# A change to a kernel

A Trainium2 kernel in raw Bass. Each change is traced through the code before it is run; then its result is given, and at the end why.

## The inputs

From the reference program:

~~~python
D_MODEL = 2048
BATCH = 1
SEQ = 256
DEPTH = 1
DEC_BATCH = 8
DEC_SEQ = 4
PAST_LEN = 2048
PAGE_SIZE = 128
A_HEADS = 8
A_DK = 128
A_DV = 128
A_KEY_WIDTH = A_HEADS * A_DK
A_WIDTH = A_HEADS * A_DV
HGRN_CHUNK = 64
B_HEADS = 16
B_KV_HEADS = 4
B_GROUP = B_HEADS // B_KV_HEADS
B_HD = 64
B_WIDTH = B_HEADS * B_HD
B_KV_WIDTH = B_KV_HEADS * B_HD
WINDOW = 128
ATTN_SCALE = 1.0 / math.sqrt(B_HD)
NEG_LOGIT = -1e30
LB_FLOOR = 1e-20
N_BUCKETS = 32
MAX_DISTANCE = 128
MIX_WIDTH = A_WIDTH + B_WIDTH
SPLIT_POINTS = (A_KEY_WIDTH,
                2 * A_KEY_WIDTH,
                2 * A_KEY_WIDTH + A_WIDTH,
                2 * A_KEY_WIDTH + 2 * A_WIDTH,
                2 * A_KEY_WIDTH + 2 * A_WIDTH + B_WIDTH,
                2 * A_KEY_WIDTH + 2 * A_WIDTH + B_WIDTH + B_KV_WIDTH)
IN_WIDTH = 2 * A_KEY_WIDTH + 2 * A_WIDTH + B_WIDTH + 2 * B_KV_WIDTH
D_FF = ((8 * D_MODEL // 3 + 255) // 256) * 256
RMS_EPS = 1e-6
_drawn_inputs = setup_inputs
def setup_inputs(seed: int = 0) -> dict:
    key = jax.random.key(seed)
    ks = jax.random.split(key, 20)
    w = min(WINDOW, PAST_LEN)
    def nrm(k, shape, scale):
        return scale * jax.random.normal(k, shape, jnp.float32)
    return {
        'x_prompt': nrm(ks[0], (BATCH, SEQ, D_MODEL), 1.0),
        'x_sample': nrm(ks[1], (DEC_BATCH, DEC_SEQ, D_MODEL), 1.0),
        'cache_k': nrm(ks[2], (DEPTH, DEC_BATCH, w, B_KV_HEADS, B_HD), 1.0),
        'cache_v': nrm(ks[3], (DEPTH, DEC_BATCH, w, B_KV_HEADS, B_HD), 1.0),
        'state_hgrn': nrm(ks[4], (DEPTH, DEC_BATCH, A_HEADS, A_DK, A_DV), 0.5),
        'norm_mix': 1.0 + nrm(ks[5], (DEPTH, D_MODEL), 0.02),
        'w_in': nrm(ks[6], (DEPTH, D_MODEL, IN_WIDTH), D_MODEL ** -0.5),
        'lower_bounds': 1.0 + nrm(ks[7], (DEPTH, A_KEY_WIDTH), 0.1),
        'hgrn_norm': 1.0 + nrm(ks[8], (DEPTH, A_DV), 0.02),
        'q_norm': 1.0 + nrm(ks[9], (DEPTH, B_HD), 0.02),
        'k_norm': 1.0 + nrm(ks[10], (DEPTH, B_HD), 0.02),
        'attn_sinks': nrm(ks[11], (DEPTH, B_HEADS), 0.5),
        'rel_bias_table': nrm(ks[12], (N_BUCKETS, B_HEADS), 0.5),
        'w_out': nrm(ks[13], (DEPTH, MIX_WIDTH, D_MODEL), MIX_WIDTH ** -0.5),
        'norm_ffn': 1.0 + nrm(ks[14], (DEPTH, D_MODEL), 0.02),
        'w_gate': nrm(ks[15], (DEPTH, D_MODEL, D_FF), D_MODEL ** -0.5),
        'w_up': nrm(ks[16], (DEPTH, D_MODEL, D_FF), D_MODEL ** -0.5),
        'w_down': nrm(ks[17], (DEPTH, D_FF, D_MODEL), D_FF ** -0.5),
    }
def setup_inputs(seed=0):
    import zlib
    import numpy as np
    out = dict(_drawn_inputs(seed))
    spreads = {}
    factors = {'hgrn_norm': 6.212, 'q_norm': 26.227, 'attn_sinks': 82.73, 'norm_ffn': 4.018}
    for name, (base, spread) in spreads.items():
        noise = np.random.default_rng([zlib.crc32(name.encode()), seed]).standard_normal(out[name].shape)
        drawn = base * np.exp(spread * noise) if base else spread * noise
        out[name] = __import__('jax').numpy.asarray(drawn.astype(out[name].dtype))
    for name, factor in factors.items():
        out[name] = (out[name] * factor).astype(out[name].dtype)
    return out
~~~

## The kernel

This version passes the check below. Parts that the changes do not touch are left out, as marked.

~~~python
import math
from contextlib import ExitStack
import numpy as np
import concourse.bass as bass
from concourse import mybir
F32 = mybir.dt.float32
F32R = mybir.dt.float32r
U8 = mybir.dt.uint8
ALU = mybir.AluOpType
ACT = mybir.ActivationFunctionType
AX = mybir.AxisListType
P = 128
D = 2048
KD = D // P
TP = 256
NB, LB = 8, 4
TS = NB * LB
T = TP + TS
NTT = 3
AH = 8
BH, KVH, G, HD = 16, 4, 4, 64
WIN = 128
# ... lines 23 to 33 left out
FC = 4
# ... lines 35 to 47 left out
S_LV = 29
# ... lines 49 to 57 left out
LEVELS = [0, 1, 2, 4, 8, 16, 32, 64]
NG, HG = 2, 4
# ... lines 60 to 67 left out
def constants():
# ... lines 69 to 73 left out
    own = np.zeros((P, NB), np.float32)
# ... lines 75 to 89 left out
def layer_kernel(nc, x_prompt, x_sample, cache_k, cache_v, state_hgrn, norm_mix, w_in, lower_bounds, hgrn_norm,
# ... lines 91 to 101 left out
    with ExitStack() as ctx:
# ... lines 103 to 114 left out
        reg_qkf = sb("reg_qkf", [P, 3 * 8 * T])
        reg_g = sb("reg_g", [P, 8, T])
        reg_v = sb("reg_v", [P, 3072])
        reg_a = sb("reg_a", [P, 3072])
        reg_t = sb("reg_t", [P, 2016])
# ... lines 120 to 131 left out
        own = small[:, 256:264]
        xT = reg_x[:, :].rearrange("p (k t) -> p k t", k=KD)
        xtok = reg_qkf[:, 0:NTT * D].rearrange("p (j d) -> p j d", j=NTT)
        q_a = reg_qkf[:, 0:8 * T].rearrange("p (h t) -> p h t", h=AH)
        k_a = reg_qkf[:, 8 * T:16 * T].rearrange("p (h t) -> p h t", h=AH)
        f_a = reg_qkf[:, 16 * T:24 * T].rearrange("p (h t) -> p h t", h=AH)
# ... lines 138 to 148 left out
        NK = WIN + TS
# ... lines 150 to 174 left out
        a_cross = reg_a[:, 2048:3072].rearrange("p (h t) -> p h t", h=AH)
# ... lines 176 to 188 left out
        acc = [ctx.enter_context(nc.psum_tensor(f"acc{i}", [P, 512], F32)) for i in range(4)]
        mx = ctx.enter_context(nc.psum_tensor("mx", [P, 4, 512], F32))
        x_slot = [mx[:, i, 0:T] for i in range(4)] + [acc[1][:, 0:T], acc[2][:, 0:T]]
        sp_bank = [mx[:, 2, 0:256], mx[:, 3, 0:256], acc[2][:, 0:256], acc[3][:, 0:256]]
        x_in = [[sem(f"x_in{j}_{half}") for half in range(2 if j < 2 else 1)] for j in range(NTT)]
# ... lines 194 to 197 left out
        masks_in = sem("masks_in")
# ... lines 199 to 283 left out
        lv_done = sem("lv_done")
        lv_kept = sem("lv_kept")
        lv_next = sem("lv_next")
        at_zero = sem("at_zero")
# ... lines 288 to 366 left out
        def _(sp):
            sp.dma_start(small[:, :], c_small).then_inc(small_in, 16)
            for half in range(2):
                cols = slice(1024 * half, 1024 * half + 1024)
                for j in range(2):
                    sp.dma_start(xtok[:, j, cols], x_prompt[0, P * j:P * j + P, cols]).then_inc(x_in[j][half], 16)
                if half == 0:
                    sp.dma_start(xtok[0:TS, 2, :], x_sample.rearrange("b l d -> (b l) d")).then_inc(x_in[2][0], 16)
# ... lines 375 to 381 left out
            for s in range(S_O, S_FFN):
                half, m = divmod(s - S_O, 8)
# ... lines 384 to 395 left out
            def store_y(cols):
                for j in range(2):
                    sp.dma_start(y_prompt[0, P * j:P * j + P, cols], xtok[:, j, cols]).then_inc(y_out, 16)
                sp.dma_start(y_sample.rearrange("b l d -> (b l) d")[:, cols], xtok[0:TS, 2, cols]).then_inc(y_out, 16)
# ... lines 400 to 409 left out
        def _(pool):
# ... lines 411 to 419 left out
            pool.dma_start(masks[:, :], c_masks).then_inc(masks_in, 16)
            pool.wait_ge(ones_set, 1)
            nc.gpsimd.memset(table[32:33, :], NEG).then_inc(at_zero, 1)
            pool.wait_ge(at_zero, 1)
# ... lines 424 to 451 left out
            for n in range(2 * KVH):
# ... lines 453 to 455 left out
                cols = slice(0, 2 * WIN) if j else slice(WIN, 2 * WIN)
                width = 2 * WIN if j else WIN
                sc = scores[:, n % 2, :, cols]
                nc.gpsimd.tensor_tensor(sc, sc, st[:, n % 2, 4, :].unsqueeze(2).broadcast_to([P, G, width]),
                                        ALU.mult).then_inc(sc_probs, 1)
# ... lines 461 to 483 left out
            nc.gpsimd.memset(reg_a[:, :], 0.0).then_inc(at_zero, 1)
            nc.gpsimd.memset(a_s, 0.0).then_inc(at_zero, 1)
# ... lines 486 to 491 left out
            def store_state(u):
                pool.wait_ge(s0_new, HG * u + HG)
# ... lines 494 to 520 left out
            pool.wait_ge(ps_out, 16 * AH // 2)
# ... lines 522 to 534 left out
        def _(act):
# ... lines 536 to 569 left out
            def evacuate(s):
# ... lines 571 to 577 left out
                elif s < S_Q:
# ... lines 579 to 581 left out
                    nc.scalar.activation(f_a[:, h, :], f_a[:, h, :], ACT.Sigmoid).then_inc(f_sig, 1)
                elif s < S_I:
                    h = s - S_Q
                    act.wait_ge(z_made, AH + h + 1)
                    if h >= 2:
                        act.wait_ge(q_made, h - 1)
                    nc.scalar.activation(sig[:, h % 2, :], q_a[:, h, :], ACT.Sigmoid).then_inc(q_sig, 1)
                elif s < S_G:
# ... lines 590 to 595 left out
                    nc.scalar.activation(iT[:, h % 2, 0:TP], acc[bank_in(s)][:, 0:TP], ACT.Copy).then_inc(i_copied, 1)
                elif s < S_O:
                    h = s - S_G
                    act.wait_ge(z_made, 2 * AH + h + 1)
# ... lines 600 to 609 left out
            def token_major():
# ... lines 611 to 616 left out
                nc.scalar.activation(v_tok[0:TS, 2, :], mx[0:TS, 1, 0:256], ACT.Copy).then_inc(vk_tok, 1)
                nc.scalar.activation(k_tok[0:TS, 1, :], mx[0:TS, 1, 256:512], ACT.Copy).then_inc(vk_tok, 1)
            def exps(n):
                j = n % 2
                cols = slice(0, 2 * WIN) if j else slice(WIN, 2 * WIN)
# ... lines 622 to 642 left out
            def q_to_rows():
# ... lines 644 to 651 left out
                for n in range(2):
                    nc.scalar.activation(kT_cache[:, n, :, WIN:NK], kvT[:, 0:2, TP:T], ACT.Copy).then_inc(kn_copied, 1)
# ... lines 654 to 670 left out
            def s_out_copy():
# ... lines 672 to 677 left out
                nc.scalar.activation(mix_h[:, :, TP:T], s_out, ACT.Copy).then_inc(so_copied, 1)
# ... lines 679 to 689 left out
            def sampled_out_copy(g):
                act.wait_ge(o_t, g + 1)
                nc.scalar.activation(q_a[:, HG * g:HG * g + HG, TP:T],
                                     sp_bank[3][:, P:2 * P].rearrange("p (h t) -> p h t", h=HG), ACT.Copy).then_inc(sm_oc, 1)
            def prompt_out_copy(h):
                act.wait_ge(po_done, h + 1)
                nc.scalar.activation(q_a[:, h, 0:TP], mx[:, h % 2, 0:TP], ACT.Copy).then_inc(po_copied, 1)
# ... lines 697 to 705 left out
            def h_squares(heads):
                act.wait_ge(g_made, AH)
                act.wait_ge(po_copied, AH)
                act.wait_ge(sm_oc, NG)
                for h in heads:
                    if h >= 4:
                        act.wait_ge(h_ssq, 1)
                    nc.scalar.activation(h_sqs[:, h % 4, :], q_a[:, h, :], ACT.Square).then_inc(h_sq, 1)
            def h_high(heads):
                act.wait_ge(unit_done, S_O)
                for h in heads:
                    act.wait_ge(h_gated, h + 1)
                    nc.scalar.activation(act_h[:, h, :], q_a[:, h, :], ACT.Copy).then_inc(hh_done, 1)
# ... lines 719 to 727 left out
            for row, gain in ((R_Q, q_norm), (R_K, k_norm)):
                act.dma_start(param_rows[row:row + 1].rearrange("o (n d) -> o n d", n=2),
                              gain.unsqueeze(1).broadcast_to([1, 2, HD])).then_inc(params_in, 16)
# ... lines 731 to 835 left out
            nc.scalar.activation(xtok[0:TS, 2, 1536:1920], mx[0:TS, 2, 0:384], ACT.Copy).then_inc(yt_copied_a, 1)
# ... lines 837 to 840 left out
        def _(dve):
# ... lines 842 to 852 left out
            def mean_square(rows, ps, width, n):
                nc.vector.tensor_scalar(rows, ps, 1.0 / width, EPS, ALU.mult, ALU.add).then_inc(ms_done, 1)
# ... lines 855 to 904 left out
            def evacuate(s):
                ps = acc[bank_in(s)][:, 0:T]
# ... lines 907 to 919 left out
                nc.vector.tensor_tensor(dst, ps, rstd1[:, :], ALU.mult).then_inc(qkv_done if s < S_F else z_made, 1)
            def finish(s):
# ... lines 922 to 928 left out
                elif S_Q <= s < S_I:
                    h = s - S_Q
                    dve.wait_ge(q_sig, h + 1)
                    nc.vector.tensor_tensor(q_a[:, h, :], q_a[:, h, :], sig[:, h % 2, :], ALU.mult).then_inc(q_made, 1)
                elif S_G <= s < S_O:
                    h = s - S_G
                    dve.wait_ge(g_sig, h + 1)
                    nc.vector.tensor_tensor(reg_g[:, h, :], reg_g[:, h, :], sig[:, h % 2, :], ALU.mult)\
# ... lines 937 to 941 left out
            def qk_norm(turns):
                for n in turns:
# ... lines 944 to 947 left out
                    nc.vector.scalar_tensor_tensor(out=dst, in0=dst, scalar=g, in1=mx[:, n % 4, 0:T],
                                                   op0=ALU.mult, op1=ALU.mult).then_inc(qk_normed, 1)
            def softmax_front(n):
                k, j = divmod(n, 2)
                cols = slice(0, 2 * WIN) if j else slice(WIN, 2 * WIN)
                width = 2 * WIN if j else WIN
                sc = scores[:, n % 2, :, cols]
# ... lines 955 to 959 left out
                ps = mx[:, 0:2, :].rearrange("p a (b s) -> p (a b) s", b=2)[:, :, 0:width]
                nc.vector.tensor_tensor(sc, ps, bias_buf[k % 2][:, :, cols], ALU.add).then_inc(sc_biased, 1)
# ... lines 962 to 969 left out
                nc.vector.tensor_scalar(mneg, st[:, n % 2, 0, :], -1.0, None, ALU.mult).then_inc(sc_max, 1)
# ... lines 971 to 974 left out
            def out_low(n):
                k, j = divmod(n, 2)
# ... lines 977 to 994 left out
            def s_bias_add(n):
# ... lines 996 to 1000 left out
                ps = mx[:, n, 0:3 * NK].rearrange("p (b s) -> p b s", b=3)[:, 0:nb, :]
                nc.vector.tensor_tensor(s_scores[:, b0:b0 + nb, 0:WIN], ps[:, :, 0:WIN],
                                        s_bias[:, 0:WIN].unsqueeze(1).broadcast_to([P, nb, WIN]), ALU.add)
                nc.vector.tensor_tensor(s_scores[:, b0:b0 + nb, WIN:NK], ps[:, :, WIN:NK],
                                        s_bias_new[:, b0:b0 + nb, :], ALU.add).then_inc(ss_biased, 1)
            def s_softmax_front():
# ... lines 1007 to 1009 left out
                nc.vector.tensor_scalar(s_st[:, 1, :], s_st[:, 0, :], -1.0, None, ALU.mult)
                nc.vector.tensor_scalar(s_st[:, 2, :], s_st[:, 0, :], -1.0, head_g[:, 3:4], ALU.mult, ALU.add)\
                    .then_inc(ss_max, 1)
            def s_softmax_back():
# ... lines 1014 to 1016 left out
                nc.vector.tensor_tensor(s_scores, s_scores, s_st[:, 4, :].unsqueeze(2).broadcast_to([P, NB, NK]),
                                        ALU.mult).then_inc(ss_probs, 1)
            def s_out_copy():
                dve.wait_ge(so_t, 2)
                for g in range(G):
                    ins = nc.vector.tensor_copy(s_out_to(g, 1), s_out_from(g, 1))
                ins.then_inc(so_copied_v, 1)
            def s_out_low():
# ... lines 1025 to 1035 stand in the diff
                    else:
                        own, ps, keep = own.unsqueeze(2), ps.unsqueeze(2), keep.unsqueeze(2)
# ... lines 1038 to 1086 stand in the diff
                g, p = divmod(u, 4)
                dve.wait_ge(sm_o, u + 1)
                for bb in range(2):
                    ps = sp_bank[1][:, P * bb:P * bb + P]
                    mine = own[:, 2 * p + bb:2 * p + bb + 1]
                    if p == 0 and bb == 0:
                        if g:
                            dve.wait_ge(o_t, g)
                        link(nc.vector.tensor_scalar(o_tok, ps, mine, None, ALU.mult))
                    else:
                        ins = nc.vector.scalar_tensor_tensor(out=o_tok, in0=ps, scalar=mine, in1=o_tok, op0=ALU.mult,
# ... lines 1098 to 1106 left out
            def new_states(u):
                g, p = divmod(u, 4)
                dve.wait_ge(s0_in[u % 4], 32 * (u // 4 + 1))
                dve.wait_ge(sm_st, u + 1)
                for hh in range(HG):
                    for bb in range(2):
                        t = TP + LB * (2 * p + bb)
                        s = s0[:, u % 4, hh, bb, :]
                        ins = nc.vector.scalar_tensor_tensor(
                            out=s, in0=s, scalar=f_a[:, HG * g + hh, t:t + 1],
                            in1=sp_bank[hh][:, P * bb:P * bb + P], op0=ALU.mult, op1=ALU.add)
                    ins.then_inc(s0_new, 1)
            def h_norm_rows():
                dve.wait_ge(h_ssq, 2)
                dve.wait_ge(ps_done, AH // 2)
                mean_square(h_rows, mx[:, 0, 0:T], P, 3)
                nc.vector.reciprocal(h_rows, h_rows).then_inc(h_rowsd, 1)
            def h_out(heads):
                def gate(h):
                    dve.wait_ge(h_normed, h + 1)
                    nc.vector.tensor_tensor(q_a[:, h, :], q_a[:, h, :], reg_g[:, h, :], ALU.mult).then_inc(h_gated, 1)
                def lows(h):
                    dve.wait_ge(hh_done, h + 1)
                    nc.vector.tensor_tensor(act_l[:, h, :], q_a[:, h, :], act_h[:, h, :].bitcast(F32),
                                            ALU.subtract).then_inc(hl_done, 1)
                for h in heads:
                    dve.wait_ge(h_bc, h + 1)
                    nc.vector.scalar_tensor_tensor(out=q_a[:, h, :], in0=q_a[:, h, :], scalar=head_g[:, 2:3],
                                                   in1=mx[:, h % 4, 0:T], op0=ALU.mult, op1=ALU.mult)\
                        .then_inc(h_normed, 1)
                    gate(h)
                for h in heads:
# ... lines 1139 to 1148 left out
            def x2_low(m):
                dve.wait_ge(xgh_done, m + 1)
                nc.vector.scalar_tensor_tensor(out=act_l[:, x2_place(m), :], in0=xT[:, m, :],
                                               scalar=gains[:, 1, m:m + 1],
                                               in1=act_h[:, x2_place(m), :].bitcast(F32),
                                               op0=ALU.mult, op1=ALU.subtract).then_inc(xgl_done, 1)
            norm1()
            for s in range(S_FFN):
# ... lines 1157 to 1184 left out
                if s == S_SA + 2:
                    s_bias_add(1)
                    s_bias_add(2)
                    s_softmax_front()
                    s_softmax_back()
                if s == S_SA + 5:
                    s_out_copy()
# ... lines 1192 to 1209 stand in the diff
                    h_out(range(4 * (s - S_HN - 2), 4 * (s - S_HN - 1)))
                if S_AT <= s + 1 < S_AT + 8:
                    continue
                if s < S_O:
                    evacuate(s)
                if S_O <= s:
                    for u in (2 * (s - S_O), 2 * (s - S_O) + 1):
# ... lines 1217 to 1220 left out
                if not (S_SM <= s < S_SM + NU or s == S_FFN - 1):
                    if s and not S_LV - 1 <= s < S_SM:
# ... lines 1223 to 1231 left out
            def gate_up(c):
                for i in range(GU):
                    t, up = divmod(i, 2)
                    n = c * FC + t
                    ps = acc[bank_gu(i)][:, 0:T]
                    dve.wait_ge(unit_done, units_ffn(c, i, False))
                    if not up:
                        if n >= 2:
                            dve.wait_ge(gate_silu, n - 1)
                        nc.vector.tensor_tensor(tmp[:, t % 2, :], ps, rstd2, ALU.mult).then_inc(gate_scaled, 1)
                        dve.wait_ge(gate_silu, n + 1)
                        nc.vector.tensor_tensor(tmp[:, 2 + t % 2, :], tmp[:, 2 + t % 2, :], rstd2, ALU.mult)\
                            .then_inc(gate_ready, 1)
                    else:
# ... lines 1246 to 1248 left out
                        nc.vector.tensor_tensor(tmp[:, 4 + t % 2, :], ps, tmp[:, 2 + t % 2, :], ALU.mult)\
# ... lines 1250 to 1279 left out
            nc.vector.tensor_copy(xtok[0:TS, 2, 1920:2048], acc[0][0:TS, 0:P]).then_inc(yt_copied_v, 1)
        @block.tensor
        def _(pe):
            mm = nc.tensor.matmul
            def x_transpose(k):
# ... lines 1285 to 1287 left out
                for j in range(NTT):
                    rows = P if j < 2 else TS
# ... lines 1290 to 1294 left out
            def spread_rms():
                for j in range(NTT):
                    rows = P if j < 2 else TS
                    pe.wait_ge(diag_made, j + 1)
                    ins = mm(mx[:, 3, P * j:P * j + rows], ones, rms_diag[:, j, 0:rows], start=True, stop=True)
# ... lines 1300 to 1314 left out
            def bias_by_distance():
                pe.wait_ge(early_in, 64)
                pe.wait_ge(at_zero, 1)
                mm(mx[0:BH, 3, 0:384], table[:, :], bucket_of, start=True, stop=True).then_inc(lut_done, 1)
# ... lines 1319 to 1338 left out
            def passes_as_they_come(bank, s, high_sem, low_sem, between, place=lambda i: i):
# ... lines 1340 to 1352 left out
            def passes_by_halves(bank, s, high_sem, low_sem, place):
# ... lines 1354 to 1386 left out
            def token_major():
# ... lines 1388 to 1394 left out
                for c in range(2):
                    nc.tensor.transpose(mx[0:TS, 1, P * c:P * c + P], kvT[:, 2 + c, TP:T], ident)
                    nc.tensor.transpose(mx[0:TS, 1, 256 + P * c:256 + P * c + P], kvT[:, c, TP:T], ident)
                    ins = nc.tensor.transpose(mx[:, 2, P * c:P * c + P], kvT[:, c, P:TP], ident)
                ins.then_inc(vk_t, 1)
            def prompt_scores(n):
                k, j = divmod(n, 2)
                width = 2 * WIN if j else WIN
# ... lines 1403 to 1408 left out
                for g in range(G):
                    par, gg = g % 2, g // 2
                    half = slice(HD * par, HD * par + HD)
                    ins = mm(mx[:, par, 256 * gg:256 * gg + width], reg_g[half, 2 * k + gg, P * j:P * j + P],
                             k_both[half, k, 0:width], start=True, stop=True)
# ... lines 1414 to 1428 left out
            def prompt_out(n):
                k, j = divmod(n, 2)
# ... lines 1431 to 1433 left out
                for g in range(G):
                    par, gg = g % 2, g // 2
                    for blk in range(1 - j, 2):
                        ins = mm(mx[HD * par:HD * par + HD, 2, P * gg:P * gg + P],
# ... lines 1438 to 1440 left out
            def sampled_scores(i):
# ... lines 1442 to 1446 left out
                else:
                    pe.wait_ge(kc_copied, i)
                    for b in (2 * i - 2, 2 * i - 1):
                        for k in range(KVH):
                            ins = mm(mx[32 * k:32 * k + 32, b // 3, NK * (b % 3):NK * (b % 3) + NK],
# ... lines 1452 to 1460 left out
            def sampled_probs():
                pe.wait_ge(ss_probs, 1)
                for n in range(2):
                    for b in range(4 * n, 4 * n + 4):
                        nc.tensor.transpose(mx[:, 2 * n, P * (b % 4):P * (b % 4) + P], s_scores[:, b, 0:WIN], ident)
                        ins = nc.tensor.transpose(mx[0:TS, 2 * n + 1, P * (b % 4):P * (b % 4) + P],
                                                  s_scores[:, b, WIN:NK], ident)
                    ins.then_inc(sp_t, 1)
            def sampled_out():
# ... lines 1470 to 1472 left out
                for b in range(NB):
                    for k in range(KVH):
                        mm(out[32 * k:32 * k + 32, b], s_probs_t[:, b, 32 * k:32 * k + 32],
                           v_cache[:, b, HD * k:HD * k + HD], start=True, stop=False)
                    for k in range(KVH):
                        ins = mm(out[32 * k:32 * k + 32, b], s_new_t[:, b, 32 * k:32 * k + 32],
                                 v_tok[0:TS, 2, HD * k:HD * k + HD], start=False, stop=True)
                ins.then_inc(so_done, 1)
            def sampled_out_turned():
                pe.wait_ge(so_tok, 1)
                pe.wait_ge(z_made, AH + 28 - S_Q)
                for b in range(NB):
                    ins = nc.tensor.transpose(acc[2 + b // 4][0:HD, P * (b % 4):P * (b % 4) + P],
# ... lines 1486 to 1507 stand in the diff
                            at = P * j + span * c
                            q = q_a[:, h, at:at + span]
                            if lv:
# ... lines 1511 to 1537 stand in the diff
                    pe.wait_ge(s0_new, HG * min(u, NU - 1) + bank + 1)
            def v_transpose(h):
                states_taken(S_VT + h, 0)
# ... lines 1541 to 1546 stand in the diff
            def sampled_keys(g):
                states_taken(S_SM + 4 * g, 2)
                pe.wait_ge(so_copied, 1)
                pe.wait_ge(so_copied_v, 1)
                pe.wait_ge(is_made, HG * g + HG)
                for hh in range(HG):
                    mm(sp_bank[2][TS * hh:TS * hh + TS, 0:P], k_a[:, HG * g + hh, TP:T], ident, start=True, stop=True)
                nc.tensor.transpose(sp_bank[2][:, P:2 * P], reg_v[:, 2048 + P * g:2048 + P * g + P], ident).then_inc(kv_t, 1)
            def sampled_heads(u):
                g, p = divmod(u, 4)
                states_taken(S_SM + u, 1)
                if u == 0:
                    pe.wait_ge(lv_kept, lv_units_through(2))
# ... lines 1560 to 1562 left out
                for hh in range(HG):
                    ins = mm(sp_bank[1][TS * hh:TS * hh + TS], q_a[:, HG * g + hh, TP:T],
                             s0[:, u % 4, hh].rearrange("p b v -> p (b v)"), start=True, stop=True)
                ins.then_inc(sm_o, 1)
                if p == 1:
                    states_taken(S_SM + u, 3)
                    pe.wait_ge(kv_copied, g + 1)
                    mm(sp_bank[3][:, 0:P], a_s[:, g, :], vt_s, start=True, stop=True).then_inc(sm_own, 1)
# ... lines 1571 to 1574 left out
            def sampled_states(u):
                g, p = divmod(u, 4)
                pe.wait_ge(v_tokd, min(S_SM + u - S_VT + 1, AH))
# ... lines 1578 to 1581 left out
                elif g:
                    pe.wait_ge(sm_oc, g)
                pe.wait_ge(v_owned, u + 1)
                for hh in range(HG):
                    rows = slice(TS * hh, TS * hh + TS)
                    ins = mm(sp_bank[hh], kt_s[rows, :],
                             v_own[rows, u % 2].rearrange("p b v -> p (b v)"), start=True, stop=True)
                ins.then_inc(sm_st, 1)
            def prompt_head(h):
                if h < 2:
                    pe.wait_ge(lv_kept, lv_units_through(7) + 2)
                    pe.wait_ge(v_tokd, AH)
                else:
                    pe.wait_ge(po_copied, h - 1)
                mm(mx[:, h % 2, 0:P], v_a[:, 0, P * h:P * h + P], a_own[:, h, 0, :], start=True, stop=True)
                mm(mx[:, h % 2, P:TP], v_a[:, 0, P * h:P * h + P], a_cross[:, h, :], start=True, stop=False)
                mm(mx[:, h % 2, P:TP], v_a[:, 1, P * h:P * h + P], a_own[:, h, 1, :], start=False, stop=True)\
# ... lines 1599 to 1605 stand in the diff
                    pe.wait_ge(ps_copied, i)
                for h in (2 * i, 2 * i + 1):
                    for j in range(2):
                        ins = nc.tensor.transpose(mx[:, 2, 256 * (h % 2) + P * j:256 * (h % 2) + P * j + P],
                                                  k_a[:, h, P * j:P * j + P], ident)
                ins.then_inc(ktp_done, 1)
            def prompt_states(i):
                pe.wait_ge(ktp_copied, i + 1)
                for h in (2 * i, 2 * i + 1):
                    for j in range(2):
                        ins = mm(mx[:, 3, P * (h % 2):P * (h % 2) + P], kt_p[:, h % 2, j, :],
                                 v_a[:, j, P * h:P * h + P], start=(j == 0), stop=(j == 1))
                ins.then_inc(ps_done, 1)
            def h_squares(b):
                pe.wait_ge(po_copied, AH)
                pe.wait_ge(h_sq, 4 * b + 4)
                for g in range(4):
                    ins = mm(mx[32 * g:32 * g + 32, 0, 0:T], whole_win[:, 32 - 2 * b:64 - 2 * b], h_sqs[:, g, :],
                             start=(b == 0), stop=(b == 1))
                ins.then_inc(h_ssq, 1)
            def h_broadcast(b):
                pe.wait_ge(h_rowsd, 1)
                pe.wait_ge(ps_copied, AH // 2)
                for g in range(4):
                    rows = slice(32 * g, 32 * g + 32)
                    if b:
                        pe.wait_ge(h_normed, g + 1)
                    mm(mx[:, g, 0:T], ident[rows, 32 * g + 2 * b:32 * g + 2 * b + 1].broadcast_to([32, P]), h_rows[rows],
                       start=True, stop=True).then_inc(h_bc, 1)
            def x2_ssq():
                pe.wait_ge(sq2_done, 2 * KD - 1)
                pe.wait_ge(ones_set, 2)
                mm(mx[:, 0, 0:T], ones2, tmp[:, 0, :], start=True, stop=True).then_inc(ssq2_done, 1)
            def at_start(s):
# ... lines 1640 to 1646 left out
                    prompt_scores(s - S_AT)
                if 0 <= s - S_AT - 2 < 8:
                    prompt_out(s - S_AT - 2)
                if S_SA <= s <= S_SA + 2:
                    sampled_scores(2 * (s - S_SA))
                if s == S_SA + 4:
                    sampled_probs()
# ... lines 1654 to 1662 stand in the diff
                    prompt_head(2 * (s - S_PO))
                    prompt_head(2 * (s - S_PO) + 1)
                if 0 <= s - S_PS < 4:
                    prompt_keys(s - S_PS)
                if s == S_HN:
                    h_squares(0)
# ... lines 1669 to 1674 stand in the diff
                    qk_squares(s // 8)
                if s == S_QKN - 2:
                    qk_squares(2)
                if s == S_QKN - 1:
                    qk_broadcast(range(0, 4))
                if s == S_QKN:
                    qk_broadcast(range(8, 10))
# ... lines 1682 to 1687 left out
                if 0 <= s - S_VT < AH:
# ... lines 1689 to 1701 left out
            def unit_free(u):
# ... lines 1703 to 1709 left out
                elif p < S_F:
                    pe.wait_ge(qkv_done, p + 1)
                elif p < S_Q:
                    pe.wait_ge(z_made, p - S_F + 1)
                elif p < S_I:
                    pe.wait_ge(z_made, AH + p - S_Q + 1)
                elif p < S_G:
                    pe.wait_ge(i_copied, p - S_I + 1)
                elif p < S_O:
                    pe.wait_ge(z_made, 2 * AH + p - S_G + 1)
                elif p < U_FFN:
                    pe.wait_ge(x_added, p - U_O + 1)
            for s in range(S_FFN):
# ... lines 1723 to 1727 left out
                if s < S_O:
# ... lines 1729 to 1734 left out
                    else:
                        passes(bank_in(s), s, KD, slice(0, P), act_h, act_l, between)
                else:
# ... lines 1738 to 1740 left out
                    if s == S_O2:
                        pe.wait_ge(hl_done, AH)
                    for n in range(2):
# ... lines 1744 to 1746 left out
                        passes(u % 4, s, 8, slice(P * n, P * n + P), a_hi, a_lo,
# ... lines 1748 to 1750 left out
            def gate_up(c):
                for i in range(GU):
                    t, up = divmod(i, 2)
                    bank = bank_gu(i)
# ... lines 1755 to 1757 left out
                    elif c == 0:
                        pe.wait_ge(x_added, 29 + i)
                    elif c == 1:
# ... lines 1761 to 1768 left out
                    if first:
                        passes_by_halves(bank, gu_slab(c), xgh_done, xgl_done, x2_place)
                        x2_ssq()
                    else:
                        passes(bank, gu_slab(c) + i, KD, slice(0, P), act_h, act_l, between, x2_place)
            def y_group(q):
# ... lines 1775 to 1778 left out
                for j in range(NTT):
                    rows = P if j < 2 else TS
# ... lines 1781 to 1784 left out
            def y_unit(i):
# ... lines 1786 to 1789 left out
                for j in range(NTT):
                    rows = P if j < 2 else TS
                    if i < 3:
                        out = mx[0:rows, j, P * i:P * i + P]
                    elif j < 2:
                        out = mx[:, 3, P * j:P * j + P]
                    else:
                        out = acc[0][0:TS, 0:P]
# ... lines 1798 to 1800 left out
            def down(c):
                half = FC * (c % 2)
                pe.wait_ge(innerl_done, FC * c + FC)
                for i in range(DN):
                    s = dn_slab(c) + i
                    pe.wait_ge(high_done, s + 1)
                    for n in range(4):
# ... lines 1808 to 1810 left out
                        elif c == NCH - 1:
# ... lines 1812 to 1820 left out
                        passes(n, dn_slab(c) + i, FC, slice(P * n, P * n + P), mix_h[:, half:half + FC, :],
                               mix_l[:, half:half + FC, :], between)
# ... lines 1823 to 1828 left out
def bank_in(s):
    return s % 2 if S_TWO <= s < S_O else s % 4
def user_ahead(u):
    return u - 2 if S_TWO + 2 <= u < S_O + 2 else u - 4
def right_halves(a, n):
    return a.rearrange("p (b two n) -> p b two n", two=2, n=n)[:, :, 1, :]
def blocks_of(a, n):
# ... lines 1836 to 1843 stand in the diff
        'q_norm', 'k_norm', 'attn_sinks', 'rel_bias_table', 'w_out', 'norm_ffn', 'w_gate', 'w_up', 'w_down']
_OUTS = [(1, TP, D), (NB, LB, D), (1, 1, WIN, KVH, HD), (1, 1, WIN, KVH, HD), (1, 1, AH, P, P),
         (1, NB, WIN, KVH, HD), (1, NB, WIN, KVH, HD), (1, NB, AH, P, P)]
def kernel(**inputs):
    import numpy as _np
    import concourse.bacc as _bacc
    from concourse import mybir as _mybir
# ... lines 1851 to 1865 left out
~~~

## The check

Each version is built for the chip and then run in the instruction-level simulator with its race detector on. The run must end, and the outputs must be finite and agree with the reference within bounds. A version can fail by a data race, a semaphore race, a deadlock, NaN or inf, wrong values, a read of memory that it has not written, or a refusal by the build. The simulator fills memory that was never written with NaN and refuses most reads of bytes that still belong to an earlier tile.

## Change 1, to the kernel above

~~~diff
--- before.py
+++ after.py
@@ -1025,11 +1025,11 @@
                 dve.wait_ge(so_copied, 2)
                 nc.vector.tensor_tensor(mix_l[:, :, TP:T], s_out, mix_h[:, :, TP:T].bitcast(F32), ALU.subtract)\
                     .then_inc(mixl_done, 1)
-            def level_merge(lv):
+            def level_merge(lv, half):
                 mask = masks[:, P * lv:P * lv + P]
-                def merge(own, ps, blocks, unit):
-                    dve.wait_ge(lv_done, unit + 1)
-                    keep = mask
+                def merge(own, bank, cols, blocks, i):
+                    ps, keep = mx[:, lv_bank(lv, half, i), cols], mask
+                    dve.wait_ge(lv_done, lv_unit(lv, half, i) + 1)
                     if lv:
                         own, keep = right_halves(own, LEVELS[lv]), right_halves(keep, LEVELS[lv])
                         ps = blocks_of(ps, LEVELS[lv])
@@ -1038,49 +1038,53 @@
                     own, ps = (a.rearrange("p (m b) n -> p m b n", m=blocks) for a in (own, ps))
                     nc.vector.copy_predicated(own, keep.unsqueeze(1).broadcast_to(list(own.shape)), ps)\
                         .then_inc(lv_kept, 1)
+                sampled = reg_t[:, 1152 + P * half:1152 + P * half + P]
                 if lv == 0:
-                    dve.wait_ge(at_zero, 3)
-                    dve.wait_ge(masks_in, 16)
-                    for b in range(4):
-                        merge(reg_a[:, 512 * b:512 * b + 512], mx[:, b, :], 4, lv_unit(0, b))
-                    merge(reg_t[:, 1152:1408], mx[:, 0, 0:256], NG, lv_unit(0, 4))
+                    if half == 0:
+                        dve.wait_ge(at_zero, 3)
+                        dve.wait_ge(masks_in, 16)
+                    for i in range(2):
+                        at = 1024 * half + 512 * i
+                        merge(reg_a[:, at:at + 512], i, slice(0, 512), 4, i)
+                    merge(sampled, 2, slice(P * half, P * half + P), 1, 2)
                     return
-                dve.wait_ge(lv_kept, lv_units_through(lv - 1))
-                for b in range(2):
-                    merge(reg_a[:, 1024 * b:1024 * b + 1024], mx[:, b, :], 8, lv_unit(lv, b))
+                dve.wait_ge(lv_kept, lv_unit(lv - 1, half + 1))
+                merge(reg_a[:, 1024 * half:1024 * half + 1024], 0, slice(0, 512), 8, 0)
                 if lv < 3:
-                    merge(reg_t[:, 1152:1408], mx[:, 3, 0:128], NG, lv_unit(lv, 2))
-            def level_up(lv):
+                    merge(sampled, 2, slice(64 * half, 64 * half + 64), 1, 2)
+            def level_up(lv, half):
                 n = LEVELS[lv]
+                heads = slice(4 * half, 4 * half + 4)
                 if lv == 0:
-                    nc.vector.tensor_tensor(reg_qkf[:, 0:8 * T], reg_qkf[:, 0:8 * T], reg_qkf[:, 16 * T:24 * T],
-                                            ALU.mult).then_inc(lv_next, 1)
+                    nc.vector.tensor_tensor(q_a[:, heads, :], q_a[:, heads, :], f_a[:, heads, :], ALU.mult)\
+                        .then_inc(lv_next, 1)
                     return
                 width = T if n < LB else TP
                 def blocks(a):
-                    return a[:, :, 0:width].rearrange("p h (b two n) -> p h b two n", two=2, n=n)
+                    return a[:, heads, 0:width].rearrange("p h (b two n) -> p h b two n", two=2, n=n)
                 nblk = width // (2 * n)
                 fl, fr = blocks(f_a)[:, :, :, 0, 0:1], blocks(f_a)[:, :, :, 1, 0:1]
                 q_r, k_l = blocks(q_a)[:, :, :, 1, :], blocks(k_a)[:, :, :, 0, :]
                 if n == 1:
                     fb, fa = fl, fr
                 else:
-                    fb, fa = fl.broadcast_to([P, AH, nblk, n]), fr.broadcast_to([P, AH, nblk, n])
+                    fb, fa = fl.broadcast_to([P, 4, nblk, n]), fr.broadcast_to([P, 4, nblk, n])
                 nc.vector.tensor_tensor(q_r, q_r, fb, ALU.mult)
                 nc.vector.tensor_tensor(k_l, k_l, fa, ALU.mult).then_inc(lv_next, 1)
-                dve.wait_ge(lv_next, lv + 1)
+                dve.wait_ge(lv_next, 2 * lv + half + 1)
                 link(nc.vector.tensor_tensor(fl, fl, fr, ALU.mult))
-            def next_level(lv):
-                dve.wait_ge(lv_done, lv_units_through(lv))
+            def next_level(lv, half):
+                dve.wait_ge(lv_done, lv_unit(lv, half + 1))
                 if lv:
-                    dve.wait_ge(lv_next, lv)
-                level_up(lv)
-            def cross_copy():
-                for b in range(2):
-                    dve.wait_ge(lv_done, lv_units_through(7) + b + 1)
-                    nc.vector.tensor_copy(a_cross[:, 4 * b:4 * b + 4, :],
-                                          mx[:, b, :].rearrange("p (h t) -> p h t", h=4)).then_inc(lv_kept, 1)
-                dve.wait_ge(lv_next, 8)
+                    dve.wait_ge(lv_next, 2 * (lv - 1) + half + 1)
+                level_up(lv, half)
+            def cross_copy(half):
+                dve.wait_ge(lv_done, lv_unit(8, half) + 1)
+                nc.vector.tensor_copy(a_cross[:, 4 * half:4 * half + 4, :],
+                                      mx[:, half, :].rearrange("p (h t) -> p h t", h=4)).then_inc(lv_kept, 1)
+                if half == 0:
+                    return
+                dve.wait_ge(lv_next, 16)
                 nc.vector.tensor_tensor(k_a[:, :, 0:P], k_a[:, :, 0:P], f_a[:, :, P:P + 1].broadcast_to([P, AH, P]),
                                         ALU.mult).then_inc(lv_next, 1)
             def sampled_take(u):
@@ -1192,18 +1196,22 @@
                 if s == S_SA + 6:
                     s_out_low()
                 if 0 <= s - S_LV < 8:
-                    level_merge(s - S_LV)
+                    level_merge(s - S_LV, 0)
+                    next_level(s - S_LV, 0)
                 if 0 <= s - S_SM - 1 < NU:
                     new_states(s - S_SM - 1)
                     finish(s - 1)
-                if 0 <= s - S_LV < 8:
-                    next_level(s - S_LV)
                 if S_LV <= s <= S_SM + NU:
                     low(s - 1 + WL, units_through(s - 1))
                 if s == S_LV + 8:
-                    cross_copy()
+                    cross_copy(0)
                 if 0 <= s - S_SM < NU:
                     sampled_take(s - S_SM)
+                if 0 <= s - S_LV < 8:
+                    level_merge(s - S_LV, 1)
+                    next_level(s - S_LV, 1)
+                if s == S_LV + 8:
+                    cross_copy(1)
                 if s == S_HN + 1:
                     h_norm_rows()
                 if s in (S_HN + 2, S_HN + 3):
@@ -1486,22 +1494,24 @@
                                               s_tok[:, HD * b:HD * b + HD], ident)
                     if b % 4 == 3:
                         ins.then_inc(so_t, 1)
-            def level(lv):
+            def level(lv, half):
                 w = P // 2 if lv else P
                 if lv:
-                    pe.wait_ge(lv_next, lv)
-                else:
+                    pe.wait_ge(lv_next, 2 * (lv - 1) + half + 1)
+                elif half == 0:
                     pe.wait_ge(q_made, AH)
                     pe.wait_ge(k_made, AH)
                     pe.wait_ge(so_tok, 1)
-                if lv == 1:
-                    pe.wait_ge(lv_kept, lv_units_through(0))
+                if lv == 1 and half:
+                    pe.wait_ge(lv_kept, lv_unit(0, 1, 2) + 1)
+                elif lv:
+                    pe.wait_ge(lv_kept, lv_unit(lv - 1, half) + 1)
                 per = 8 if lv else 4
-                for b in range(16 // per):
-                    if lv > 1:
-                        pe.wait_ge(lv_kept, lv_unit(lv - 1, b) + 1)
+                for b in range(8 // per):
+                    if (lv, half, b) == (0, 1, 1):
+                        pe.wait_ge(lv_kept, lv_unit(0, 0, 2) + 1)
                     for i in range(per):
-                        h, j = divmod(per * b + i, 2)
+                        h, j = divmod(8 * half + per * b + i, 2)
                         n = LEVELS[lv]
                         span = max(2 * n, 32)
                         for c in range(P // span):
@@ -1511,27 +1521,31 @@
                                 q = right_halves(q, n)
                             keys = n if n >= 16 else span
                             wide = w * span // P
-                            ins = mm(mx[span * c:span * c + keys, b, w * i + wide * c:w * i + wide * c + wide],
+                            ins = mm(mx[span * c:span * c + keys, lv_bank(lv, half, b),
+                                        w * i + wide * c:w * i + wide * c + wide],
                                      k_a[:, h, at:at + keys], q, start=True, stop=True)
                     ins.then_inc(lv_done, 1)
                 if lv < 3:
-                    pe.wait_ge(lv_kept, lv_units_through(lv - 1) if lv else 1)
-                    for g in range(NG):
-                        q = q_a[:, HG * g:HG * g + HG, TP:T]
-                        out = mx[:, 3 if lv else 0, w * g:w * g + w]
-                        if lv:
-                            q = q.rearrange("p h (b two n) -> p h b two n", two=2, n=LEVELS[lv])[:, :, :, 1, :]
-                        for hh in range(HG):
-                            ins = mm(out[TS * hh:TS * hh + TS], k_a[:, HG * g + hh, TP:T], q, start=True, stop=True)
+                    if lv == 0 and half:
+                        pe.wait_ge(lv_kept, lv_unit(0, 0, 1) + 1)
+                    elif (lv, half) == (1, 0):
+                        pe.wait_ge(lv_kept, lv_unit(0, 1) + 1)
+                    elif lv:
+                        pe.wait_ge(lv_kept, lv_unit(lv, half))
+                    q = q_a[:, HG * half:HG * half + HG, TP:T]
+                    out = mx[:, lv_bank(lv, half, 2), w * half:w * half + w]
+                    if lv:
+                        q = q.rearrange("p h (b two n) -> p h b two n", two=2, n=LEVELS[lv])[:, :, :, 1, :]
+                    for hh in range(HG):
+                        ins = mm(out[TS * hh:TS * hh + TS], k_a[:, HG * half + hh, TP:T], q, start=True, stop=True)
                     ins.then_inc(lv_done, 1)
-            def cross():
-                pe.wait_ge(lv_next, 8)
-                for b in range(2):
-                    pe.wait_ge(lv_kept, lv_unit(7, b) + 1)
-                    for i in range(4):
-                        h = 4 * b + i
-                        ins = mm(mx[:, b, P * i:P * i + P], k_a[:, h, 0:P], q_a[:, h, P:TP], start=True, stop=True)
-                    ins.then_inc(lv_done, 1)
+            def cross(half):
+                pe.wait_ge(lv_next, 14 + half + 1)
+                pe.wait_ge(lv_kept, lv_unit(7, half) + 1)
+                for i in range(4):
+                    h = 4 * half + i
+                    ins = mm(mx[:, half, P * i:P * i + P], k_a[:, h, 0:P], q_a[:, h, P:TP], start=True, stop=True)
+                ins.then_inc(lv_done, 1)
             def states_taken(s, bank):
                 u = s - S_SM - 1
                 if u >= 0:
@@ -1541,6 +1555,8 @@
                 pe.wait_ge(i_copied, h + 1)
                 if h:
                     pe.wait_ge(v_tokd, h)
+                else:
+                    pe.wait_ge(lv_kept, lv_unit(0, 1, 1) + 1)
                 for j in range(2):
                     ins = nc.tensor.transpose(sp_bank[0][:, P * j:P * j + P], iT[:, h % 2, P * j:P * j + P], ident)
                 ins.then_inc(v_t, 1)
@@ -1599,7 +1615,7 @@
                     .then_inc(po_done, 1)
             def prompt_keys(i):
                 if i == 0:
-                    pe.wait_ge(lv_next, 9)
+                    pe.wait_ge(lv_next, 17)
                     pe.wait_ge(s0_new, HG * NU)
                     pe.wait_ge(sm_oc, NG)
                 else:
@@ -1654,9 +1670,9 @@
                 if s == S_SA + 5:
                     sampled_out_turned()
                 if 0 <= s - S_LV < 8:
-                    level(s - S_LV)
+                    level(s - S_LV, 0)
                 if s == S_LV + 8:
-                    cross()
+                    cross(0)
                 if 0 <= s - S_SM - 1 < NU:
                     sampled_states(s - S_SM - 1)
                 if 0 <= s - S_PO < 4:
@@ -1669,6 +1685,10 @@
                 if s == S_QKN:
                     qk_broadcast(range(4, 8))
             def in_the_middle(s):
+                if 0 <= s - S_LV < 8:
+                    level(s - S_LV, 1)
+                if s == S_LV + 8:
+                    cross(1)
                 if s == 2:
                     spread_rms()
                 if s in (5, 9):
@@ -1836,8 +1856,12 @@
     return a.rearrange("p (b n) -> p b n", n=n)
 def x2_place(m):
     return (m + 8) % KD
-def lv_unit(lv, b):
-    return (0, 5, 8, 11, 13, 15, 17, 19, 21)[lv] + b
+def lv_unit(lv, half, i=0):
+    return (0, 6, 10, 14, 16, 18, 20, 22, 24)[lv] + half * (3, 2, 2, 1, 1, 1, 1, 1, 1)[lv] + min(i, 1 if 0 < lv < 3 else i)
+def lv_bank(lv, half, i):
+    if lv:
+        return 3 if i == 2 else half
+    return ((0, 1, 2), (3, 2, 1))[half][i]
 def lv_units_through(lv):
     return lv_unit(lv + 1, 0)
 _INS = ['x_prompt', 'x_sample', 'cache_k', 'cache_v', 'state_hgrn', 'norm_mix', 'w_in', 'lower_bounds', 'hgrn_norm',
~~~

### Trace

1. Hunks in order.
 - DVE `level_merge(lv, half)`: four heads at a time; banks from `lv_bank`; sampled part in `reg_t[:, 1152 + P*half : +P]`.
 - `level_up`, `next_level`, `cross_copy`: per half; `lv_next` rises twice per level.
 - DVE step order: half 0 first, half 1 after `sampled_take`.
 - PE `level`, `cross`: per half, new `lv_kept` waits.
 - `v_transpose(0)`: new `lv_kept` wait; `prompt_keys`: 9 becomes 17.
 - PE placement: half 0 in `at_start`, half 1 first in `in_the_middle`.
 - `lv_unit`, `lv_bank`: new numbering.

2. Unit numbers. Level 0: 0,1,2 and 3,4,5. Level 1: 6,7 and 8,9 (i=2 becomes 1 through `min`). Level 2: 10,11 and 12,13. Levels 3 to 7: 14/15 up to 22/23. Cross: 24/25. `lv_unit(lv, 2)` gives the next base: 6, 10, 14, 16, ..., 24. PE increments `lv_done` in this order: level(0,0) gives two banks and then the sampled one, making 3; level(0,1) makes 6; level 1 makes 10; level 2 makes 14; level 7 ends at 24; cross at 26. DVE merges in the same order, so `lv_kept` matches.

3. `lv_next`. `level_up(lv, half)` increments once, so its value is 2*lv+half+1: 1, 2, 3, ..., 16. PE `level(lv, half)` waits `2 * (lv - 1) + half + 1`, which is the previous level of its own half: level(1,0) waits 1, level(7,1) waits 14. `cross(half)` waits 15 and 16. The copy's tail waits 16 and makes 17, which is what `prompt_keys` waits for.

4. Heads and columns. At level 0, per=4 and b in 0..1: `8*half + 4*b + i` gives indices 8..15 for half 1, heads 4 to 7. The merge target is `1024*half + 512*i`, the same order. At lv≥1, per=8 and b=0. Sampled: PE writes `w*half : +w`, so bank 2 columns 0:128 and bank 1 columns 128:256 at level 0, then bank 3 columns 0:64 and 64:128. The merge slices agree. With `blocks` 1 the shape is [P,1,128,1] at level 0, and the mask is 128 wide.

5. Does PE write a level 0 bank that DVE still reads? The skill page on PSUM calls any two engines in one bank and quadrant a collision. Half 0 uses 0, 1, 2 after `so_tok`, as the old code used all four. Half 1 uses bank 3 first, new in this phase. Its b=1 goes to bank 2, which held the half 0 sampled unit 2: the wait is `lv_unit(0, 0, 2) + 1` = 3. Its sampled part goes to bank 1, which held unit 1; the wait is 2 and already met.

6. Level 1. (1,0) writes bank 0, held by unit 0: wait 1. Its sampled part writes bank 3, held by unit 3: wait `lv_unit(0, 1) + 1` = 4. (1,1) writes bank 1, last held by unit 5: wait `lv_unit(0, 1, 2) + 1` = 6. Its sampled part shares bank 3 with unit 7: wait `lv_unit(1, 1)` = 8, so unit 7 has been merged.

7. Level 2: bank 0 waits 7 (unit 6 merged), sampled waits 10; half 1 waits 9, and sampled waits 12, past unit 11. A middle trip, (5,1), waits `lv_unit(4,1)+1` = 18, merging unit 17. `cross(0)` waits 23 and `cross(1)` waits 24. `prompt_head` waits 24+2 = 26, both copies done. Every reuse of banks 0, 1 and 3 is guarded.

8. `v_transpose(0)` writes `sp_bank[0]`, which is bank 2, last held by unit 4. It waits `lv_unit(0, 1, 1) + 1` = 5. Could that hang? It needs `i_copied` 1. `S_I` is 28, since 1536 columns of q, k, v take 12 units before the 8 f and 8 q units. The call therefore comes no earlier than step 29, after level(0,1) in the same middle. DVE merges unit 4 in step 29 behind `low`, which waits for no unit later than that of step 28.

9. Are q_a, k_a and f_a overwritten under PE? `next_level(lv, 0)` waits `lv_unit(lv, 1)`, so every half 0 matmul, sampled included, is done. `level_up` then touches only `heads`; level(lv,1) reads heads 4 to 7. Half 1 waits for the next base. The f fold waits `2*lv + half + 1` and is linked as before. The final k_a product covers all heads; it follows `lv_done` 26 on DVE, so both cross reads are finished.

10. DVE against itself. The skill page on VectorE says a same-engine read after write needs a wait. Merge (lv, half) waits `lv_unit(lv-1, half+1)`, covering its own region's last merge. `next_level` waits `2*(lv-1)+half+1` for q and k. Level 0 half 1 drops the `at_zero` and `masks_in` waits, but half 0 passed them earlier on this queue.

11. Sampled consumers. `sampled_heads(0)` waits `lv_units_through(2)` = 14, so both halves of a_s are kept and bank 3 is free. It also needs q_a from `level_up(2, 0)`, `lv_next` 5. Its step cannot precede 32, since kept 14 arrives in DVE step 31. At 32 and on, level(3,1) stands first in the middle and waits 6. `new_states` reads f_a sampled columns; levels of n≥4 use width TP and leave them alone. The lines at 1560 and the keys' call site are left out.

12. Is there a cycle from the new DVE order? In step s DVE runs merge and up for half 0, `new_states` (fed by PE at the start of s), `low`, `sampled_take` (PE middle), then half 1 (also PE middle, earlier). PE's middle level needs only step s-1 of half 1 and, below level 3, the half 0 merges that open DVE step s. `evacuate` came after `sampled_take` already. No cycle closes.

13. Unwritten reads. Merges at large n read whole banks 0 and 1, while matmuls fill only `keys` rows. Level 0 writes all 512 columns on all partitions of both banks, so old finite data fill the rest. Bank 3 merges read only their own 64 columns, and rows `TS*hh` cover all 128. Operands remain within four dims, [P,4,nblk,n].

14. Weighing. No count, bank or order fails. The riskiest access is the sampled matmul of (1,1) into bank 3 beside DVE's merge of half 0; `pe.wait_ge(lv_kept, lv_unit(lv, half))` with 8 closes it. What remains is any hidden wait on the renumbered semaphores. The forecast is a pass.

Verdict before the run: it passes the check (chance of passing: 87 in 100).

### Result

The version passed the check. It also gave the right result on a Trainium2 chip.

## Why change 1 passed

A near version failed with a data race:

~~~text
PsumBankConflict: PSUM bank conflict (core 0): PE WRITE(mx) and the earlier DVE READ(mx) both use PSUM bank 7, partitions 0-31, and nothing orders them: the earlier instruction is DVE instruction #247 and engine PE is only synchronized with DVE instructions through #243.
Prior Instruction I-2493 : DVE CopyPredicated wait:S[lv_done]>=8 out=[dt.float32@reg_t_set+1153:[[2016, 128], [2, 64]]] in=[dt.uint8@masks_set+129:[[1024, 128], [2, 64]], dt.float32@mx_set+1536:[[2048, 128], [1, 64]]]  update:S[lv_kept]++1
[cut]
~~~

From that version to this one:

~~~diff
--- before.py
+++ after.py
@@ -1529,8 +1529,8 @@
                     if lv == 0 and half:
                         pe.wait_ge(lv_kept, lv_unit(0, 0, 1) + 1)
-                    elif lv == 1:
+                    elif (lv, half) == (1, 0):
                         pe.wait_ge(lv_kept, lv_unit(0, 1) + 1)
                     elif lv:
-                        pe.wait_ge(lv_kept, lv_unit(lv - 1, half + 1))
+                        pe.wait_ge(lv_kept, lv_unit(lv, half))
                     q = q_a[:, HG * half:HG * half + HG, TP:T]
                     out = mx[:, lv_bank(lv, half, 2), w * half:w * half + w]
~~~

The narrowest place is bank 3 of `mx` at level 1, which the message counts as PSUM bank 7. Both halves put their sampled products there, since `lv_bank` gives 3 when `i == 2`. Half 0 fills columns 0 to 63 as unit 7 and half 1 fills columns 64 to 127 as unit 9. The columns are disjoint, but the skill page on PSUM makes bank and quadrant the unit of collision, and the message applies the bank rule too.

DVE merges unit 7 after `lv_done` 8, and that merge raises `lv_kept` to 8. PE's `level(1, 1)` first waits for 6, which leaves unit 7 open. Before its sampled matmuls, `pe.wait_ge(lv_kept, lv_unit(lv, half))` now waits for `lv_unit(1, 1)` = 8, so the read is over.

The near version took the branch `elif lv == 1:` for both halves and waited only for `lv_unit(0, 1) + 1` = 4. Its message names a `CopyPredicated` waiting for `lv_done` 8 and reading `mx_set+1536`, 64 wide: bank 3 and the unit 7 merge. The PE instruction is not named; it is likely the sampled matmul of `level(1, 1)`.

At level 2 the old `lv_unit(lv - 1, half + 1)` gave 8 and 10, and 10 leaves unit 11 open. The new waits are 10 and 12. No run shows a conflict at level 2.

The trace in hindsight. The forecast was right. Step 6 decided it, with its wait of 8 past unit 7, and step 14 named the same access.

Step 13 is false in "Level 0 writes all 512 columns on all partitions of both banks". There `span` is 32 and `wide` is 32, so each partition gets 4 x 32 = 128 of a bank's 512 columns, the diagonal blocks. Other columns hold older data. Also false there is "Bank 3 merges read only their own 64 columns": the level 0 merge of unit 3 reads all 512.

Steps 8 and 11 infer call steps from left-out lines. The passing run settles the doubt about a cycle and, for the simulator, the reads of columns that level 0 does not write. The chip gave the right result as well.

To carry over. When one stage is split into halves that share a PSUM bank, check that the second half's write waits for the other engine's read of the first half's part, even where the columns are disjoint. Recount that wait's value for each level and half.
